# A change to a kernel

A Trainium2 kernel in Tile. Each change is traced through the code before it is run; then its result is given, and at the end why.

## The inputs

From the reference program:

~~~python
D_MODEL = 2048
BATCH = 1
SEQ = 1024
DEPTH = 1
HEAD_DIM = 128
N_Q_HEADS = 8
N_KV_HEADS = 2
GQA_GROUP = N_Q_HEADS // N_KV_HEADS
ATTN_WIDTH = N_Q_HEADS * HEAD_DIM
KV_WIDTH = N_KV_HEADS * HEAD_DIM
WINDOW = 128
BLOCK = 128
SPAN = BLOCK + 2 * WINDOW
N_BUCKETS = 32
MAX_DISTANCE = 128
POOL_SIZES = (2, 4, 8, 16)
N_POOL_GROUPS = len(POOL_SIZES)
POOL_WIDTH = D_MODEL // 2
POOL_GROUP_WIDTH = POOL_WIDTH // N_POOL_GROUPS
SPLIT_WIDTHS = (ATTN_WIDTH, KV_WIDTH, KV_WIDTH, ATTN_WIDTH, POOL_WIDTH, POOL_WIDTH)
SPLIT_POINTS = tuple(int(s) for s in np.cumsum(SPLIT_WIDTHS)[:-1])
IN_WIDTH = int(sum(SPLIT_WIDTHS))
N_BRANCHES = 2
EPS = 1e-6
NEG_INF = -1e30
kernel_name = "hybrid_swa_pool_gated_encoder"
_drawn_inputs = setup_inputs
def setup_inputs(seed: int = 0) -> dict:
    key = jax.random.key(seed)
    ks = jax.random.split(key, 18)
    D = D_MODEL
    nrm = lambda k, shape, s: jax.random.normal(k, shape, jnp.float32) * s
    return {
        "x": nrm(ks[0], (BATCH, SEQ, D), 1.0),
        "c": nrm(ks[1], (BATCH, D), 1.0),
        "rel_bias_table": nrm(ks[2], (N_BUCKETS, N_Q_HEADS), 0.5),
        "w_ada": nrm(ks[3], (DEPTH, D, 3 * D), 0.1 * D ** -0.5),
        "b_ada": nrm(ks[4], (DEPTH, 3 * D), 0.02),
        "pre_norm_g": 1.0 + nrm(ks[5], (DEPTH, D), 0.05),
        "post_norm_g": 1.0 + nrm(ks[6], (DEPTH, D), 0.05),
        "w_in": nrm(ks[7], (DEPTH, D, IN_WIDTH), D ** -0.5),
        "attn_sink": nrm(ks[8], (DEPTH, N_Q_HEADS), 0.5),
        "w_pool_group": nrm(ks[9], (DEPTH, N_POOL_GROUPS, POOL_GROUP_WIDTH, POOL_GROUP_WIDTH),
                            POOL_GROUP_WIDTH ** -0.5),
        "pool_scale": 1.0 + nrm(ks[10], (DEPTH, POOL_WIDTH), 0.1),
        "w_branch_attn": nrm(ks[11], (DEPTH, ATTN_WIDTH, D), ATTN_WIDTH ** -0.5),
        "w_branch_pool": nrm(ks[12], (DEPTH, POOL_WIDTH, D), POOL_WIDTH ** -0.5),
        "w_merge": nrm(ks[13], (DEPTH, D, N_BRANCHES * D), D ** -0.5),
        "b_merge": nrm(ks[14], (DEPTH, N_BRANCHES * D), 0.02),
        "w_out": nrm(ks[15], (DEPTH, D, D), D ** -0.5),
    }
def setup_inputs(seed=0):
    import zlib
    import numpy as np
    out = dict(_drawn_inputs(seed))
    spreads = {}
    factors = {'rel_bias_table': 8.0,
     'b_ada': 2.788,
     'pre_norm_g': 8.0,
     'post_norm_g': 8.0,
     'attn_sink': 8.0,
     'pool_scale': 8.0,
     'w_branch_attn': 5.722,
     'b_merge': 37.48}
    for name, (base, spread) in spreads.items():
        noise = np.random.default_rng([zlib.crc32(name.encode()), seed]).standard_normal(out[name].shape)
        drawn = base * np.exp(spread * noise) if base else spread * noise
        out[name] = __import__('jax').numpy.asarray(drawn.astype(out[name].dtype))
    for name, factor in factors.items():
        out[name] = (out[name] * factor).astype(out[name].dtype)
    return out
~~~

## The kernel

This version passes the check below. Parts that the changes do not touch are left out, as marked.

~~~python
import math
from collections import deque
from contextlib import ExitStack
import numpy as np
import concourse.bass as bass
import concourse.tile as tile
from concourse import mybir
from concourse.masks import make_identity
from concourse._compat import with_exitstack
F32 = mybir.dt.float32
F32R = mybir.dt.float32r
AF = mybir.ActivationFunctionType
# ... lines 13 to 16 left out
P = 128
S = 1024
D = 2048
KT = D // P
# ... lines 21 to 29 left out
COL_Q, COL_K, COL_V, COL_GA, COL_U, COL_GP = 0, 1024, 1280, 1536, 2560, 3584
HALF = KT // 2
SEEDED = ("z0", "z1")
MOVING = ("B11", "T3", "T2", "B21", "T4", "T1", "B22")
@with_exitstack
def encoder_layer(ctx: ExitStack, tc: tile.TileContext, x, c, table, w_ada, b_ada, pre_g,
# ... lines 36 to 42 left out
    def pool(name, bufs=1, **kw):
        return tc.tile_pool(name=name, bufs=bufs, reuse_waits="tile", **kw)
    const = ctx.enter_context(pool("const"))
    big = ctx.enter_context(pool("big", 56))
    wp = ctx.enter_context(pool("wpool"))
    dram = ctx.enter_context(tc.tile_pool(name="dram", bufs=1, space=DRAM))
    psum = ctx.enter_context(tc.tile_pool(name="psum", bufs=4, space=PSUM))
    cnt, pairs_, last_mm, last_lo, last_hi = [0], [0], [None], [None], [None]
    def uid(s):
        cnt[0] += 1
        return f"{s}_{cnt[0]}"
    def bank(tag, name="b"):
        return psum.tile([P, 512], F32, tag=tag, name=uid(name), bufs=1 if tag in SEEDED else 2)
    def slot(name, dt=F32R, shape=(P, 512)):
        return big.tile(list(shape), dt, tag="big", name=uid(name))
    def f32(ap):
        return ap.bitcast(F32)
    def split(hi, lo, src):
        last_hi[0] = nc.scalar.activation(hi, src, AF.Copy)
        return nc.vector.tensor_tensor(lo, src, f32(hi), ALU.subtract)
# ... lines 63 to 67 left out
    def add(o, a, b, eng=None):
        (eng or nc.vector).tensor_tensor(o, a, b, ALU.add)
    def sub(o, a, b, eng=None):
        (eng or nc.vector).tensor_tensor(o, a, b, ALU.subtract)
# ... lines 72 to 82 left out
    sc = const.tile([P, KT], F32, name="sc")
    modc = const.tile([P, 2, KT], F32, name="modc")
    rstd = const.tile([P, NB], F32, name="rstd")
    NIN = 4608
    KS = 4
    RAMP = 6
# ... lines 89 to 100 left out
    mt_d = {n: dram.tile([KS * P, 512], F32, name=f"mt_{n}") for n in ("T1", "T2", "T3", "T4")}
    def put(op, name, j, src):
        hi, lo = op[name][j] or (slot(f"{name}h"), slot(f"{name}l"))
        split(hi, lo, src)
        op[name][j] = (hi, lo)
    def new_op(n=4):
        return {m: [None] * n for m in MOVING}
    def pre_op(j, h1, h2, tmp):
        sub(h1[j][1], h1[j][1], h1[j][0])
        t2 = tmp()
        sub(t2, h2[j][1], h1[j][1])
        return t2
    def ktile(kh, j):
        return 2 * j + kh
    def load_raws(w, n0, row0, js):
        nj = len(js)
        r0 = row0 + ktile(0, js[0]) * P
        rows = w[r0:r0 + 2 * nj * P, n0:n0 + 256].rearrange("(j k p) n -> k p j n", k=2, p=P)
        if nj == 2:
            r = wp.tile([P, 2, 2, 256], F32, tag="raw", name=uid("raw"), bufs=4)
            halves = [r[:, 0], r[:, 1]]
        else:
            halves = [wp.tile([P, 4, 256], F32, tag="raw", name=uid("raw"), bufs=4) for _ in range(2)]
        for kh in range(2):
            load(halves[kh], rows[kh])
        return [[h[:, :, nt * P:(nt + 1) * P] for h in halves] for nt in range(2)]
    def load_parts(ev, part):
        parts = {}
        for blk in ("22", "21", "11", "12"):
            parts[blk] = ev.tile([P, 512], F32, tag="ev", name=uid("part"))
            load(parts[blk], part(blk))
        return parts
    def strassen(w, n0, row0, js, op, finish, part=None, raws=None, swap=False):
        nj = len(js)
        raws = raws or fetched.popleft()
        (a11, a12), (a21, a22) = raws
        parts = load_parts(evs[0], part) if callable(part) else part
        def prep(src):
            hi = wp.tile([P, nj, P], F32R, tag="whi", name=uid("whi"), bufs=4)
            lo = wp.tile([P, nj, P], F32R, tag="wlo", name=uid("wlo"), bufs=4)
            last_lo[0] = split(hi, lo, src)
            return hi, lo
        def product(wts, mov, ps, fresh=False):
            hi, lo = wts
            for n, (w_, m_) in enumerate(((hi, 0), (hi, 1), (lo, 0))):
                for i, j in enumerate(js):
                    last_mm[0] = nc.tensor.matmul(ps, w_[:, i], op[mov][j][m_],
                                                  start=fresh and i == 0 and n == 0,
                                                  stop=i == nj - 1 and n == 2, skip_group_check=True)
        def new(name):
            return evs[0].tile([P, 512], F32, tag="ev", name=uid(name))
        def read(name, blk, ps):
            t = new(name)
            if part is None or name == "u2":
                nc.scalar.activation(t, ps, AF.Copy)
                ps = t
            if part is not None:
                add(t, ps, parts[blk])
            return t
        def result(blk, ps):
            if part is None:
                finish(blk, ps, None, new("c"))
            else:
                finish(blk, ps, parts[blk], parts[blk])
        pairs_[0] += 1
        bx, bz, bv = bank("mm", "X"), bank(SEEDED[pairs_[0] % 2], "Z"), bank("mm", "V")
        product(prep(a11), "B11", bx, True)
        nc.scalar.activation(bz, bx, AF.Copy)
        yield
        s3 = wp.tile([P, nj, P], F32, tag="ws", name=uid("ws"))
        sub(s3, a11, a21)
        product(prep(s3), "T3", bv, True)
        p7 = read("p7", "22", bv)
        yield
        add(a21, a21, a22)
        sub(a11, a21, a11)
        product(prep(a11), "T2", bz)
        u2 = read("u2", "21", bz)
        yield
        product(prep(a12), "B21", bx)
        result("11", bx)
        sub(a12, a12, a11)
        yield
        def t4():
            product(prep(a22), "T4", bv)
            finish("21", bv, u2, u2)
        def t1():
            product(prep(a21), "T1", bz)
            u4 = new("u4")
            nc.scalar.activation(u4, bz, AF.Copy)
            add(p7, p7, u4)
            finish("22", None, None, p7)
        for f in (t1, t4) if swap else (t4, t1):
            f()
            yield
        product(prep(a12), "B22", bz)
        result("12", bz)
        yield
    def block(d, n0):
        def at(blk):
            r0 = n0 + (P if blk[0] == "2" else 0)
            s0 = 512 if blk[1] == "2" else 0
            return d[r0:r0 + P, s0:s0 + 512]
        return at
    def to_dram(dst):
        def finish(blk, ps, addend, res):
            if ps is not None and addend is None:
                nc.scalar.activation(res, ps, AF.Copy)
            elif ps is not None:
                add(res, ps, addend)
            store(dst(blk), res)
        return finish
    late, evs, fetched, wanted_w = [], [None], deque(), deque()
    def fetch_weights():
        if wanted_w:
            fetched.append(load_raws(*wanted_w.popleft(), range(4)))
    def flush():
        if late:
            next(late.pop())
    def run(gen, side=None, every=(0, 2, 4, 6), at=None, then=None, ahead=True):
        for i in range(7):
            if i == 2:
                flush()
            else:
                next(gen)
            for f in (then or {}).get(i, ()):
                f()
            if i == 3 and ahead:
                fetch_weights()
            if at and i == at[0]:
                at[1]()
            if side and i in every:
                placed(side.popleft())
        late.append(gen)
    def weight_of(n0):
        return (w_in, n0) if n0 < NIN else (w_merge, n0 - NIN)
# ... lines 237 to 241 left out
    evs[0] = ev = ev_ctx.enter_context(pool("ev1", 9, side="right"))
    early = ExitStack()
    ep = early.enter_context(pool("early", side="right"))
    rows = ev.tile([P, 512], F32, tag="ev", name="rows")[0:104, 0:P]
    for r0, src in ((0, c[0]), (16, b_ada[0, 0:D]), (32, b_ada[0, D:2 * D]),
                    (48, pre_g[0]), (64, b_merge[0]), (96, pool_scale[0])):
        n = src.shape[0] // P
        side_load(rows[r0:r0 + n, :], src.rearrange("(r p) -> r p", p=P))
# ... lines 250 to 252 left out
    pr = bank("at")
    nc.tensor.transpose(pr[:, 0:104], rows, ident[0:104, 0:104])
    nc.vector.tensor_copy(cols, pr[:, 0:104])
    nc.scalar.activation(sc, cols[:, 0:16], AF.Silu)
    scz = xa2.tile([P, KT, 32], F32, name="scz")
    nc.vector.memset(scz, 0.0)
    nc.vector.tensor_copy(scz[:, :, 0], sc)
    XT = [rp.tile([P, HALF, 512], F32, name=f"XT{s}") for s in range(2)]
    xts = {}
    def fetch_rows_of_x(s):
        for si in range(4 * s, 4 * s + 4):
            for q in range(4):
                xts[si, q] = slot("xt", F32)
                (nc.scalar.dma_start if si < 2 and q % 2 else load)(xts[si, q], x[si * P:(si + 1) * P, q * 512:(q + 1) * 512])
    junk = [bank("at", "junk") for _ in range(2)]
    def norm_rows(si):
        ssq = ep.tile([P, 8], F32, tag="ssq", name=f"ssq{si}", bufs=4)
        for q in range(4):
            xt = xts[si, q]
            if q % 2 == 0:
                nc.scalar.activation(junk[0], xt, AF.Square, accum_out=ssq[:, q:q + 1])
            else:
                nc.vector.scalar_tensor_tensor(junk[1], xt, 1.0, xt, op0=ALU.mult, op1=ALU.mult,
                                               accum_out=ssq[:, q:q + 1])
        nc.vector.tensor_reduce(ssq[:, 4:5], ssq[:, 0:4], op=ALU.add, axis=AX.X)
        nc.scalar.activation(ssq[:, 5:6], ssq[:, 4:5], AF.Sqrt, bias=eps_t, scale=1.0 / D)
        nc.vector.reciprocal(rstd[:, si:si + 1], ssq[:, 5:6])
        for q in range(2):
            xt = xts[si, q]
            if q == 0:
                nc.vector.tensor_scalar(xt, xt, rstd[:, si:si + 1], None, op0=ALU.mult)
            else:
                nc.scalar.activation(xt, xt, AF.Copy, scale=rstd[:, si:si + 1])
            pt = bank(("mm", SEEDED[si % 2])[q], "XT1")
            for j in range(4):
                nc.tensor.transpose(pt[:, j * P:(j + 1) * P], xt[:, j * P:(j + 1) * P], ident)
            dst = XT[si // 4][:, 4 * q:4 * q + 4, (si % 4) * P:(si % 4 + 1) * P]
            src = pt.rearrange("p (k t) -> p k t", k=4)
            if q == 0:
                nc.vector.tensor_copy(dst, src)
            else:
                nc.scalar.activation(dst, src, AF.Copy)
    def ada_cols(kc, m, g, n=512):
        return w_ada[kc * P:(kc + 1) * P, g * D + m * n:g * D + (m + 1) * n]
    last_pm = [None]
    def mod_columns(m, acc, n=512):
        nk = n // P
        pm = bank("at", "PM")
        for g in range(2):
            for k in range(nk):
                last_pm[0] = nc.tensor.matmul(pm[:, nk * g + k:nk * g + k + 1],
                                              acc[:, g, k * P:(k + 1) * P], ones, start=True, stop=True)
        ks = slice(nk * m, nk * m + nk)
        add(modc[:, :, ks], pm[:, 0:2 * nk].rearrange("p (g k) -> p g k", g=2),
            cols[:, 16:48].rearrange("p (g k) -> p g k", g=2)[:, :, ks])
        nc.vector.scalar_tensor_tensor(modc[:, 1, ks], modc[:, 1, ks], 1.0,
                                       cols[:, 48 + nk * m:48 + nk * m + nk], op0=ALU.add, op1=ALU.mult)
    def new_acc():
        return xa2.tile([P, 2, 512], F32, tag="acc", name=uid("acc"))
    def ada_slots(m, queue):
        tiles = []
        for kc in range(KT):
            tiles.append(slot("ada", F32, (P, 2, 256)))
            queue(tiles[kc], w_ada[kc * P:(kc + 1) * P, 0:2 * D].rearrange("p (g n) -> p g n", g=2)
                  [:, :, m * 256:(m + 1) * 256])
        return tiles
    def modulation(m, tiles):
        pv = []
        def step(b):
            if b == 0:
                pv.extend(bank("sc", "GEMV")[:, 0:256] for _ in range(2))
            with ExitStack() as order:
                order.enter_context(tc.manual_schedule(engines={mybir.EngineType.PE}))
                for g in range(2):
                    for kc in range(4 * b, 4 * b + 4):
                        r = kc % 4 * 32
                        nc.tensor.matmul(pv[g][r:r + 32, :], scz[:, kc, :], tiles[kc][:, g], start=b == 0,
                                         stop=b == 3, tile_position=(0, r))
            if b == 3:
                acc = new_acc()[:, :, 0:256]
                nc.scalar.activation(acc[:, 0], pv[0], AF.Copy)
                nc.vector.tensor_copy(acc[:, 1], pv[1])
                mod_columns(m, acc, 256)
        return [lambda b=b: step(b) for b in range(4)]
    def modulation_steps(m):
        st_ = {}
        def step(kc):
            if kc == 0:
                st_["acc"] = new_acc()
            if kc == KT:
                mod_columns(m, st_["acc"])
                return
            acc = st_["acc"]
            at = xa.tile([P, 2, 512], F32, tag="xa", name=uid("ada"))
            for g in range(2):
                side_load(at[:, g], ada_cols(kc, m, g))
            if kc == 0:
                nc.vector.tensor_scalar(acc, at, sc[:, 0:1], None, op0=ALU.mult)
            else:
                nc.vector.scalar_tensor_tensor(acc, at, sc[:, kc:kc + 1], acc, op0=ALU.mult, op1=ALU.add)
        return [lambda kc=kc: step(kc) for kc in range(KT + 1)]
    def modulate(eng, t, k):
        a, b = modc[:, 1, k:k + 1], modc[:, 0, k:k + 1]
        if eng is nc.scalar:
            eng.activation(t, t, AF.Identity, scale=a, bias=b)
        else:
            eng.tensor_scalar(t, t, a, b, op0=ALU.mult, op1=ALU.add)
    op = new_op()
    PAIRS = (NIN + 2 * D) // 256
    ORDER = ([COL_K, COL_V] + [b + i * 256 for i in range(4) for b in (COL_Q, COL_GA)]
             + [b + i * 256 for i in range(4) for b in (COL_U, COL_GP)]
             + [NIN + i * 256 for i in range(16)])
    def claim(js):
        for j in js:
            for name in MOVING:
# ... lines 368 to 392 stand in the diff
            s_()
    fetch_rows_of_x(0)
    fetch_rows_of_x(1)
    ada = [ada_slots(0, load)]
# ... lines 397 to 418 stand in the diff
        for n, f in enumerate(modulation(m, ada[m])):
            side[g0 + (m - 1) * n] = f
        for n, f in enumerate(fill_steps(m)):
            side[f0 + 2 * n] = f
    def ramp_pair(jj, i, parts, at):
        w, n0 = weight_of(ORDER[i])
        dst = block(part_d, ORDER[i]) if jj else block(ramp_d[i], 0)
# ... lines 426 to 433 stand in the diff
    parts = {}
    for i in range(RAMP):
        ramp_pair(0, i, None, (4, lambda: parts.update({0: load_parts(ev, block(ramp_d[0], 0))}))
                  if i == RAMP - 1 else None)
    assert not side
    ramp.close()
    pev = ramp.enter_context(pool("rampev", 6))
    for i in range(RAMP):
        ramp_pair(1, i, parts[i], (3, lambda i=i: parts.update({i + 1: load_parts(pev, block(ramp_d[i + 1], 0))}))
                  if i < RAMP - 1 else None)
    flush()
    ramp.close()
    xa = mid.enter_context(pool("xa", 5))
    i = RAMP
    def pass1(n, side, every=(0, 2, 4, 6), then=None):
        nonlocal i
        for m in range(n):
            w, n0 = weight_of(ORDER[i])
            run(strassen(w, n0, 0, range(4), op, to_dram(block(part_d, ORDER[i]))),
                side, every, None, then if m == n - 1 else None)
            i += 1
    gate_ctx = ExitStack()
    gp = gate_ctx.enter_context(pool("gatep"))
    gacc = gp.tile([P, D], F32, name="gacc")
    def gate_step(kc, q):
        qs = slice(q * 1024, (q + 1) * 1024)
        at = xa.tile([P, 1024], F32, tag="xa", name=uid("gada"))
        side_load(at, w_ada[kc * P:(kc + 1) * P, 2 * D + q * 1024:2 * D + (q + 1) * 1024])
        if kc == 0:
            nc.vector.tensor_scalar(gacc[:, qs], at, sc[:, 0:1], None, op0=ALU.mult)
        else:
            nc.vector.scalar_tensor_tensor(gacc[:, qs], at, sc[:, kc:kc + 1], gacc[:, qs],
                                           op0=ALU.mult, op1=ALU.add)
    tab = gp.tile([33, NH], F32, name="tab")
    lines = {}
    def fetch_lines():
        nc.gpsimd.memset(tab, 1.0)
        side_load(tab[0:32, :], table)
        lines["oh"] = ev.tile([P, 512], F32, tag="ev", name="oh")[0:33, :]
        side_load(lines["oh"], onehot)
    def bias_lines():
        oh = lines["oh"]
        pb = bank("sc")
        nc.tensor.matmul(pb[0:NH, :], tab, oh, start=True, stop=True)
        bl = ev.tile([P, 512], F32, tag="ev", name="bl")[0:NH, :]
        nc.scalar.activation(bl, pb[0:NH, :], AF.Copy)
# ... lines 480 to 484 left out
    def gate_columns():
        pg = bank("at")
# ... lines 487 to 489 left out
    def gate_row():
        pt = bank("at")
        nc.tensor.transpose(pt[0:KT, 0:P], gcol, ident)
        add(grow[:, 2], pt[0:KT, 0:P], grow[:, 0])
# ... lines 494 to 498 left out
    def weight_sums(n, tile_):
        q, j = n // 4, n % 4
        r0, n0 = (q // 2 * 8 + 2 * j) * P, q % 2 * 512
        t = [[tile_() for _ in range(2)] for _ in range(2)]
        for k in range(2):
            for h_ in range(2):
                side_load(t[k][h_], w_out[r0 + k * P:r0 + (k + 1) * P, h_ * 1024 + n0:h_ * 1024 + n0 + 512])
        def sums():
            (a11, a21), (a12, a22) = t
            sub(a21, a11, a21)
            sub(a22, a22, a21)
            add(a11, a11, a22)
            sub(a12, a12, a22)
            for n, s_ in enumerate((a11, a21, a12, a22)):
                side_store(ws_d[q][j * P:(j + 1) * P, n * 512:(n + 1) * 512], s_)
        return sums
    def with_sums(steps, first, stride, ns, tile_):
        got = {}
        def begin(f, n):
            got[n] = weight_sums(n, tile_)
            f()
        def end(f, n):
            f()
            got.pop(n)()
        for i_, n in enumerate(ns):
            a, b = first + i_ * stride, first + i_ * stride + 3
            steps[a] = lambda f=steps[a], n=n: begin(f, n)
# ... lines 526 to 528 left out
    steps += [lambda kc=kc, q=q: gate_step(kc, q) for q in range(2) for kc in range(KT)]
# ... lines 530 to 535 left out
    side = deque(with_sums(steps, 14, 6, range(9), in_ring))
    side.extend((gate_columns, gate_row))
    side.insert(9, bias_lines)
    side[3] = lambda f=side[3]: (f(), fetch_gate_row(), fetch_lines())
# ... lines 540 to 545 left out
    evs[0] = ev = ev_ctx.enter_context(pool("ev1b", 6, side="right"))
    mid = ExitStack()
    sp = mid.enter_context(pool("src"))
    H = [sp.tile([P, HALF, 512], F32, name=f"H{s}") for s in range(2)]
    h = {HALF + k: [H[s][:, k] for s in range(2)] for k in range(HALF)}
    def x_tile():
        return sp.tile([P, 512], F32, tag="xt2", name=uid("xt"), bufs=8)
# ... lines 553 to 557 left out
    def turn_x(si, q, xt):
        with tc.issue_after(last_hi[0].ins):
            nc.scalar.activation(xt, xt, AF.Copy, scale=rstd[:, si:si + 1])
        pt = bank("sc")
        for j in range(4):
            nc.tensor.transpose(pt[:, j * P:(j + 1) * P], xt[:, j * P:(j + 1) * P], ident)
        nc.scalar.activation(H[si // 4][:, 4 * q:4 * q + 4, (si % 4) * P:(si % 4 + 1) * P],
                             pt.rearrange("p (k t) -> p k t", k=4), AF.Copy)
    held, AHEAD = {}, 5
    def x_step(n):
        if n < 2 * NB:
            held[n] = fetch_x(n // 2, n % 2)
        if n >= AHEAD:
            turn_x((n - AHEAD) // 2, n % 2 ^ AHEAD % 2, held.pop(n - AHEAD))
    steps = [lambda n=n: x_step(n) for n in range(2 * NB + AHEAD)]
    steps += [lambda k=k, s=s: modulate((nc.scalar, nc.vector)[s], h[k][s], k) for k in h for s in range(2)]
    h1, h2 = ({j: h[HALF + ktile(kh, j)] for j in range(4)} for kh in range(2))
    t2 = {}
    def pre(j):
        t2[j] = pre_op(j, h1, h2, x_tile)
    steps += [lambda j=j: pre(j) for j in range(4)]
    every = (0, 1, 3, 4, 6)
    steps += [lambda: None] * (len(every) * (PAIRS - i) - len(steps))
    side = deque(with_sums(steps, 2 * NB + 1, 4, range(9, 16), x_tile))
    def put_all(o, name, h1, h2, t2):
        for j in range(4):
            src = {"B11": h1[j][0], "T3": h1[j][0], "T2": t2[j], "B21": h2[j][0], "T4": h2[j][0],
                   "T1": h1[j][1], "B22": h2[j][1]}[name]
            put(o, name, j, src)
            if name == "B11":
                sub(h1[j][0], t2[j], h1[j][0])
            elif name == "B21":
                sub(h2[j][0], h2[j][0], t2[j])
    def refill(*h):
        o = new_op()
        part_of = lambda *names: [lambda n=n: put_all(o, n, *h) for n in names]
        return o, {4: part_of("B11")}, part_of("T3", "T2"), {0: part_of("B21"), 1: part_of("T4"),
                                                             3: part_of("T1"), 5: part_of("B22")}
    op2, ahead, before, among = refill(h1, h2, t2)
    pass1(PAIRS - i, side, every, ahead)
    assert not side
    all_of(before)
    op = op2
    pidx = [0]
    side = deque()
    def next_pair(every=(0, 1, 3, 4, 6), then=None):
        n = ORDER[pidx[0]]
        w, n0 = weight_of(n)
        run(strassen(w, n0, HALF * P, range(4), op, to_dram(block(proj_d, n)),
                     block(part_d, n)), side, every, None, then)
        pidx[0] += 1
    next_pair(then=among)
    mid.close()
    for _ in range(3):
        next_pair()
    with pool("attn") as ap:
        kv = {}
        def take_kv(kvh, what, halves=(0, 1)):
            if 0 in halves:
                kv[what] = tuple(ap.tile([P, S], F32R, tag=what + n, name=uid(what)) for n in ("hi", "lo"))
            hi, lo = kv[what]
            col = (COL_K if what == "k" else COL_V) + kvh * P
            for s in halves:
                sl = slice(s * 512, (s + 1) * 512)
                raw = ap.tile([P, 512], F32, tag="raw", name=uid("kvr"), bufs=2)
                load(raw, proj_d[col:col + P, sl])
                src = raw
                if what == "v":
                    src = bank("at")
                    for j in range(4):
                        nc.tensor.transpose(src[:, j * P:(j + 1) * P], raw[:, j * P:(j + 1) * P], ident)
                split(hi[:, sl], lo[:, sl], src)
        qraw, q, bt, g, pr, pv = {}, {}, {}, {}, {}, {}
        LAG_T, LAG_V = 1, 2
        UNITS = [(hp, j) for hp in range(NH // 2) for j in range(NB)]
        def fetch_q(u):
            hp, j = UNITS[u]
            for e in range(2):
# ... lines 636 to 639 left out
                qraw[e] = ap.tile([P, 512], F32, tag="raw", name=uid("qr"), bufs=2)
                load(qraw[e], proj_d[COL_Q + h * P:COL_Q + (h + 1) * P, j * P:j * P + 512])
        def split_q(e):
            hi = ap.tile([P, 512], F32R, tag=f"qhi{e}", name=uid("qhi"))
            lo = ap.tile([P, 512], F32R, tag=f"qlo{e}", name=uid("qlo"))
            nc.scalar.activation(hi, qraw[e], AF.Copy, scale=P ** -0.5)
            nc.vector.scalar_tensor_tensor(lo, qraw[e], P ** -0.5, f32(hi), op0=ALU.mult, op1=ALU.subtract)
            q[e] = hi, lo
# ... lines 648 to 657 left out
        def scores(u, e):
# ... lines 659 to 663 left out
            sps = bank("sc", "SCORE")[:, 0:n * P]
# ... lines 665 to 667 left out
            p = ap.tile([P, SPAN], F32, tag="p", name=uid("p"), bufs=3)[:, 0:n * P]
            m = ap.tile([P, 4], F32, tag="m", name=uid("m"), bufs=4)
            off = P if j == 0 else 0
            nc.vector.tensor_tensor_reduce(out=p, in0=sps, in1=bt[e][:, off:off + n * P],
                                           scale=-1.0, scalar=nsink_t[:, h:h + 1], op0=ALU.add,
                                           op1=ALU.min, accum_out=m[:, 1:2])
            nc.scalar.activation(p, p, AF.Exp, bias=m[:, 1:2], scale=-1.0, accum_out=m[:, 2:3])
            nc.scalar.activation(m[:, 3:4], sink_t[:, h:h + 1], AF.Exp, bias=m[:, 1:2])
            add(m[:, 2:3], m[:, 2:3], m[:, 3:4])
            nc.vector.reciprocal(m[:, 3:4], m[:, 2:3])
            nc.scalar.activation(p, p, AF.Copy, scale=m[:, 3:4])
            pr[u, e] = p
        def turn(u, e):
            _, n = blk(UNITS[u][1])
            if e == 0:
                pv[u] = [ap.tile([P, 3, 2, P], F32R, tag=f"pp{i}", name=uid("pp")) for i in range(2)]
            p = pr.pop((u, e))
            pt = bank("at", "PT")
            for i in range(n):
                nc.tensor.transpose(pt[:, i * P:(i + 1) * P], p[:, i * P:(i + 1) * P], ident)
            split(pv[u][0][:, 0:n, e], pv[u][1][:, 0:n, e], pt[:, 0:n * P].rearrange("p (b q) -> p b q", b=n))
        def values(u):
            hp, j = UNITS[u]
            b0, n = blk(j)
            (vhi, vlo), (phi, plo) = kv["v"], pv.pop(u)
            po = bank("at", "PV")[:, 0:2 * P]
# ... lines 694 to 730 left out
        while side:
            next_pair()
    PAD = 8
    with pool("pool") as pp:
        pooled, sil = {}, {}
        def window(g, w, j):
# ... lines 737 to 743 left out
            while n < w:
                nxt = pp.tile([P, S + 2 * PAD], F32, tag="win", name=f"win{i}_{n}", bufs=2)
                d0, d1 = (1, 0) if n == 1 else (n // 2, n // 2)
                lo_, hi_ = lo_ + d0, hi_ - d1
                add(nxt[:, lo_:hi_], cur[:, lo_ - d0:hi_ - d0], cur[:, lo_ + d1:hi_ + d1])
# ... lines 749 to 756 left out
            hi = pp.tile([P, S], F32R, tag="phi", name=f"phi{i}", bufs=2)
            lo = pp.tile([P, S], F32R, tag="plo", name=f"plo{i}", bufs=2)
            split(hi, lo, win)
            pooled[i] = (hi, lo)
        wg = {}
        def mix(g, j):
            i = 2 * g + j
            if j == 0:
# ... lines 765 to 768 left out
                split(gh, gl, raw)
# ... lines 770 to 775 left out
            for s in range(2):
                sl = slice(s * 512, (s + 1) * 512)
                ps = bank("at")
                for k in range(2):
                    hi, lo = pooled[2 * g + k]
                    nc.tensor.matmul(ps, gh[:, k, wn], hi[:, sl], start=k == 0, stop=False)
                    nc.tensor.matmul(ps, gh[:, k, wn], lo[:, sl], start=False, stop=False)
                    nc.tensor.matmul(ps, gl[:, k, wn], hi[:, sl], start=False, stop=k == 1)
                nc.vector.scalar_tensor_tensor(sg[:, sl], ps, cols[:, 96 + i:97 + i], sg[:, sl],
                                               op0=ALU.mult, op1=ALU.mult)
            store(yp_d[i * P:(i + 1) * P, :], sg)
        for g, w in enumerate(POOLS):
            for j in range(2):
                side.append(lambda g=g, w=w, j=j: window(g, w, j))
            for j in range(2):
                side.append(lambda g=g, j=j: mix(g, j))
        while side:
            next_pair((2, 5))
    ysrc = ExitStack()
    sp = ysrc.enter_context(pool("ysrc"))
    def y_steps(yd, store_to):
        def get(k, s):
            t = sp.tile([P, 512], F32, tag="y", name=uid("y"), bufs=16)
            load(t, yd[k * P:(k + 1) * P, s * 512:(s + 1) * 512])
            h1, h2, _ = store_to
            (h1, h2)[k % 2].setdefault(k // 2, []).append(t)
        def pre(j):
            h1, h2, t2 = store_to
            t2[j] = pre_op(j, h1, h2, lambda: sp.tile([P, 512], F32, tag="tf", name=uid("tf"), bufs=4))
        return [lambda k=k, s=s: get(k, s) for k in range(8) for s in range(2)] + \
# ... lines 806 to 813 stand in the diff
        o = new_op()
        fill = lambda n: [lambda: put_all(o, n, *h)]
        return o, {4: fill("B11"), 5: fill("T3"), 6: fill("T2")}, fill("B21") + fill("T4") + fill("T1") + fill("B22")
    op2, ahead, before = early_fill(*ys[0])
    next_pair(then=ahead)
    flush()
    ev_ctx.close()
    ev_ctx = ExitStack()
    evs[0] = ev = ev_ctx.enter_context(pool("ev3", 6, side="right"))
    for b, w in enumerate((w_ba, w_bp)):
        op = op2
        all_of(before)
        if b == 0:
            side.extend(y_steps(yp_d, ys[1]))
        else:
            ysrc.close()
            ev_ctx.close()
            ev_ctx = ExitStack()
            evs[0] = ev = ctx.enter_context(pool("ev4", 4, side="right"))
            mr = ctx.enter_context(pool("mraw", 4 * KS, side="right"))
            m_t, mt2 = {}, []
            for _ in range(2):
                t = mr.tile([P, 2, 512], F32, tag="raw2", name=uid("mt"), bufs=2)
                mt2 += [t[:, 0], t[:, 1]]
            op_m = new_op(KS)
            def merged_sums(j):
                sub(m_t[2 * j, 1], m_t[2 * j, 1], m_t[2 * j, 0])
                sub(mt2[j], m_t[2 * j + 1, 1], m_t[2 * j, 1])
        gates = {}
        def fetch_gate(i, blk, b=b):
            gt = ev.tile([P, 512], F32, tag="gt", name=uid("gt"), bufs=4)
# ... lines 845 to 849 left out
        for _ in range(4):
            fetch_gate(*wanted.popleft())
        for i in range(8):
            def finish(blk, ps, addend, res, gates=gates, i=i, b=b):
                gt = gates.pop((i, blk))
                if ps is not None and addend is None:
                    nc.vector.tensor_tensor(res, ps, gt, ALU.mult)
                else:
                    if ps is not None:
                        add(res, ps, addend)
                    nc.vector.tensor_tensor(res, res, gt, ALU.mult)
                if b == 0:
                    store(block(mp_d, i * 256)(blk), res)
                else:
                    if i < KS:
                        dst = mr.tile([P, 512], F32, tag="mraw", name=uid("mr"))
                        m_t[2 * i + (blk[0] == "2"), int(blk[1]) - 1] = dst
                    else:
                        dst = ev.tile([P, 512], F32, tag="pv", name=uid("pv"), bufs=2)
                    load(dst, block(mp_d, i * 256)(blk))
                    add(dst, dst, res)
                    if i >= KS:
                        store(block(m_d, i * 256)(blk), dst)
                    elif blk == "12":
                        merged_sums(i)
                if wanted:
                    fetch_gate(*wanted.popleft())
            if b == 1 and i == 7:
                side.extend([lambda: None] * 3)
                side.extend(lambda j=j: put(op_m, "B11", j, m_t[2 * j, 0]) for j in range(KS))
            ahead = None
            if b == 0 and i == 7:
                op2, ahead, before = early_fill(*ys[1])
            run(strassen(w, i * 256, 0, range(4), op, finish), side,
                (0, 2, 4) if b == 0 else range(7), None, ahead)
# ... lines 885 to 889 left out
    PRODUCTS = (("B11", "a11"), ("T2", "s2"), ("B21", "a12"), ("T3", "s3"), ("T1", "s1"), ("T4", "a22"),
                ("B22", "s4"))
    BLOCKS = (0, 1, 3, 2)
    ORDERS = [PRODUCTS] * 3 + [tuple(PRODUCTS[n] for n in (0, 2, 1, 3, 5, 4, 6))]
    SUMS = ("s1", "s3", "s4", "s2")
    SETS = (("sc", "sc", "at", "at"), ("mm", "mm", *SEEDED))
    queue = deque((q, w) for n, q in enumerate(BLOCKS) for _, w in ORDERS[n])
    loaded, ready = deque(), deque()
    def load_wo():
# ... lines 899 to 901 left out
        tiles = []
        for g in range(0, KS, 2):
            r = wp.tile([P, 2, 512], F32, tag="raw", name=uid("wr"), bufs=4)
            if name[0] == "a":
                r0, n0 = (q // 2 * 8 + 2 * g) * P, (int(name[1]) - 1) * 1024 + q % 2 * 512
                load(r, w_out[r0:r0 + 4 * P, n0:n0 + 512]
# ... lines 908 to 911 left out
            tiles += [r[:, 0], r[:, 1]]
        loaded.append(tiles)
    def prep_wo():
        if not loaded:
            return
        ws = []
        for src in loaded.popleft():
            if len(queue) + len(loaded) == 1:
                hi, lo = slot("whi"), slot("wlo")
            else:
                hi = wp.tile([P, 512], F32R, tag="whi", name=uid("whi"), bufs=4)
                lo = wp.tile([P, 512], F32R, tag="wlo", name=uid("wlo"), bufs=4)
            split(hi, lo, src)
            ws.append((hi, lo))
        ready.append(ws)
    def product(mov, banks, fresh, by_rows=False, prepare=True):
        ws = ready.popleft()
# ... lines 929 to 931 left out
        for t, j in order:
            hi, lo = op[mov][j]
            wh, wl = ws[j]
            ts_ = slice(t * P, (t + 1) * P)
            for n, (m_, w_) in enumerate(((hi, wh), (hi, wl), (lo, wh))):
                nc.tensor.matmul(banks[t], m_[:, ts_], w_, start=fresh and j == 0 and n == 0,
                                 stop=j == KS - 1 and n == 2, skip_group_check=True)
        if prepare:
            prep_wo()
    def four(tag, bufs=4):
        return [ev.tile([P, 512], F32, tag=tag, name=uid(tag), bufs=bufs) for _ in range(4)]
    def at_rows(d, blk, t, i):
        r0, n0 = (int(blk[1]) - 1) * 512 + t * P, (int(blk[0]) - 1) * (d.shape[1] // 2) + i * 512
        return d[r0:r0 + P, n0:n0 + 512]
    def out_sums(i, banks, fetch_op, keep=None):
        bx, bz = banks
        def tiles(tag):
            return four(tag) if keep is None else [mslot("po") for _ in range(4)]
# ... lines 950 to 954 left out
        def copied(name, ps):
            for t in range(4):
                r = ev.tile([P, 512], F32, tag="pv", name=uid("c"), bufs=2) if keep is None else mslot("po")
                nc.scalar.activation(r, ps[t], AF.Copy)
                done(name, t, r)
        def summed(name, r, ps):
            for t in range(4):
                add(r[t], ps[t], r[t])
                done(name, t, r[t])
        product("B11", bx, True)
        for t in range(4):
            nc.scalar.activation(bz[t], bx[t], AF.Copy)
        fetch_op(0)
        product("T2", bz, False)
        u2 = tiles("ev")
        for t in range(4):
            nc.scalar.activation(u2[t], bz[t], AF.Copy)
        fetch_op(1)
        product("B21", bx, False)
        copied("11", bx)
        fetch_op(2)
        product("T3", bz, False)
        u3 = tiles("gt")
        for t in range(4):
            nc.scalar.activation(u3[t], bz[t], AF.Copy)
        fetch_op(3)
        product("T1", bx, True)
        summed("22", u3, bx)
        fetch_op(4)
        product("T4", bz, False)
        copied("21", bz)
        fetch_op(5)
        product("B22", bx, False)
        summed("12", u2, bx)
        fetch_op(6)
    def put_first(n):
        if n == 0:
            for j in range(KS):
                put(op, "B21", j, m_t[2 * j + 1, 0])
# ... lines 994 to 998 left out
    def later_sums(j):
        b = [[mslot("lm") for _ in range(2)] for _ in range(2)]
        t2 = mslot("lt")
# ... lines 1002 to 1052 left out
        junk = ev.tile([P, 512], F32, tag="pv", name=uid("jk"), bufs=2)
# ... lines 1054 to 1065 left out
    def opening(banks, r12, then):
        bx, bz = banks
        product("B11", bx, True)
        for t in range(4):
            nc.scalar.activation(bz[t], bx[t], AF.Copy)
        then()
        product("T2", bz, False)
        seeded(bz, r12)
        product("B21", bx, False)
    def ev_tile(tag):
        return ev.tile([P, 512], F32, tag=tag, name=uid("po"), bufs=4)
    bx, bz = new_banks(2)
# ... lines 1078 to 1105 left out
    bx, bz = new_banks(3)
# ... lines 1107 to 1188 left out
~~~

## The check

Each version is built for the chip and then run in the instruction-level simulator with its race detector on. The run must end, and the outputs must be finite and agree with the reference within bounds. A version can fail by a data race, a semaphore race, a deadlock, NaN or inf, wrong values, a read of memory that it has not written, or a refusal by the build. The simulator fills memory that was never written with NaN and refuses most reads of bytes that still belong to an earlier tile. Tile gives a tile its slot at its first write; tiles of one tag take their slots in the order in which the code first writes them, while other ready work may be reordered; a deadlock over slots is found when the kernel is built.

## Change 1, to the kernel above

~~~diff
--- before.py
+++ after.py
@@ -368,25 +368,31 @@
                 op[name][j] = slot(f"{name}h"), slot(f"{name}l")
                 for t in op[name][j]:
                     nc.gpsimd.memset(f32(t)[:, 0:1], 0.0)
+    def tiles_of(j):
+        return [[XT[s][:, ktile(kh, j)] for s in range(2)] for kh in range(2)]
+    def difference(j):
+        (b11, b12), _ = tiles_of(j)
+        sub(b12, b12, b11)
     def fill_steps(j):
-        (b11, b12), (b21, b22) = [[XT[s][:, ktile(kh, j)] for s in range(2)] for kh in range(2)]
+        (b11, b12), (b21, b22) = tiles_of(j)
         k1, k2 = ktile(0, j), ktile(1, j)
         t2 = []
         def begin():
-            modulate(nc.scalar, b11, k1)
+            modulate(nc.vector, b11, k1)
+            nc.scalar.activation(b12, b12, AF.Copy, scale=modc[:, 1, k1:k1 + 1])
+            modulate(nc.vector, b22, k2)
             put(op, "B11", j, b11)
-            modulate(nc.vector, b12, k1)
-            modulate(nc.vector, b22, k2)
-            modulate(nc.scalar, b21, k2)
         def sums():
             t2.append(rp.tile([P, 512], F32, tag="tf", name=uid("tf"), bufs=2))
-            sub(b12, b12, b11)
             sub(t2[0], b22, b12)
             sub(b11, t2[0], b11)
+        def third():
+            modulate(nc.scalar, b21, k2)
+            put(op, "T2", j, t2[0])
         def fourth():
             put(op, "B21", j, b21)
             sub(b21, b21, t2[0])
-        return [begin, sums, lambda: put(op, "T3", j, b11), lambda: put(op, "T2", j, t2[0]), fourth,
+        return [begin, sums, lambda: put(op, "T3", j, b11), third, fourth,
                 lambda: put(op, "T4", j, b21), lambda: put(op, "T1", j, b12), lambda: put(op, "B22", j, b22)]
     def all_of(steps):
         for s_ in steps:
@@ -397,22 +403,104 @@
     for si in range(NB):
         norm_rows(si)
     early.close()
+    difference(0)
     claim((0,))
+    raws = [load_raws(*weight_of(ORDER[0]), 0, (0, 1))]
     ada.append(ada_slots(1, load))
     claim((1,))
-    raws = [load_raws(*weight_of(ORDER[i]), 0, (0, 1)) for i in range(3)]
+    raws += [load_raws(*weight_of(ORDER[i]), 0, (0, 1)) for i in (1, 2)]
     mark = const.tile([P, 1], F32, name="mark")
     come = ada[1][KT - 3][:, 0, 0:1]
     with tc.issue_after(nc.gpsimd.tensor_tensor(mark, come, come, ALU.add).ins):
         ada += [ada_slots(m, side_load) for m in (2, 3)]
-    for m in range(2):
-        all_of(modulation(m, ada[m]))
-        if m == 1:
-            with tc.issue_after(last_pm[0].ins):
-                for tag in SEEDED * 5:
-                    hi = op["B11"][0][0]
-                    nc.tensor.matmul(bank(tag, "OPEN"), hi[:, 0:P], hi, start=True, stop=True)
-        all_of(fill_steps(m))
+    all_of(modulation(0, ada[0]))
+    all_of(fill_steps(0))
+    for j in (1, 2, 3):
+        difference(j)
+    def opening_pair(finish):
+        (a11, a12), (a21, a22) = raws[0]
+        def prep(src):
+            hi = wp.tile([P, 2, P], F32R, tag="whi", name=uid("whi"), bufs=4)
+            lo = wp.tile([P, 2, P], F32R, tag="wlo", name=uid("wlo"), bufs=4)
+            last_lo[0] = split(hi, lo, src)
+            return hi, lo
+        def prep_slot(src):
+            t = slot("wf")
+            hi, lo = (t[:, k * 256:(k + 1) * 256].rearrange("p (j n) -> p j n", j=2) for k in range(2))
+            split(hi, lo, src)
+            return hi, lo
+        def third(wts, mov, ps, j, start=False, stop=False):
+            hi, lo = wts
+            for n, (w_, m_) in enumerate(((hi, 0), (hi, 1), (lo, 0))):
+                last_mm[0] = nc.tensor.matmul(ps, w_[:, j], op[mov][j][m_], start=start and n == 0,
+                                              stop=stop and n == 2, skip_group_check=True)
+        pairs_[0] += 1
+        bx, bz, bv = bank("mm", "X"), bank(SEEDED[pairs_[0] % 2], "Z"), bank("mm", "V")
+        bw = bank(SEEDED[1 - pairs_[0] % 2], "W")
+        wts = {"B11": prep(a11)}
+        s3 = wp.tile([P, 2, P], F32, tag="ws", name=uid("ws"))
+        sub(s3, a11, a21)
+        wts["T3"] = prep(s3)
+        add(a21, a21, a22)
+        sub(a11, a21, a11)
+        wts["T2"] = prep(a11)
+        wts["B21"] = prep(a12)
+        sub(a12, a12, a11)
+        for name, src in (("T4", a22), ("T1", a21), ("B22", a12)):
+            wts[name] = prep_slot(src)
+        m1, f1 = modulation(1, ada[1]), fill_steps(1)
+        with tc.manual_schedule(engines={mybir.EngineType.PE}):
+            m1[0]()
+            third(wts["B11"], "B11", bx, 0, True)
+            m1[1]()
+            third(wts["T3"], "T3", bv, 0, True)
+            third(wts["T2"], "T2", bz, 0, True)
+            third(wts["B21"], "B21", bw, 0, True)
+            m1[2]()
+            m1[3]()
+            for _ in range(6):
+                hi = op["B11"][0][0]
+                nc.tensor.matmul(bank("sc", "OPEN"), hi[:, 0:P], hi, start=True, stop=True)
+        f1[0]()
+        third(wts["B11"], "B11", bx, 1, stop=True)
+        c11 = ev.tile([P, 512], F32, tag="ev", name=uid("c"))
+        nc.scalar.activation(c11, bx, AF.Copy)
+        f1[1]()
+        add(bz, bz, c11)
+        yield
+        f1[2]()
+        third(wts["T3"], "T3", bv, 1)
+        p7 = ev.tile([P, 512], F32, tag="ev", name=uid("p7"))
+        nc.scalar.activation(p7, bv, AF.Copy)
+        yield
+        f1[3]()
+        third(wts["T2"], "T2", bz, 1)
+        u2 = ev.tile([P, 512], F32, tag="ev", name=uid("u2"))
+        nc.scalar.activation(u2, bz, AF.Copy)
+        yield
+        f1[4]()
+        third(wts["B21"], "B21", bw, 1, stop=True)
+        finish("11", bw, c11, c11)
+        yield
+        f1[5]()
+        third(wts["T4"], "T4", bv, 0)
+        third(wts["T4"], "T4", bv, 1, stop=True)
+        finish("21", bv, u2, u2)
+        yield
+        f1[6]()
+        third(wts["T1"], "T1", bz, 0)
+        third(wts["T1"], "T1", bz, 1)
+        u4 = ev.tile([P, 512], F32, tag="ev", name=uid("u4"))
+        nc.scalar.activation(u4, bz, AF.Copy)
+        add(p7, p7, u4)
+        finish("22", None, None, p7)
+        yield
+        f1[7]()
+        third(wts["B22"], "B22", bz, 0)
+        third(wts["B22"], "B22", bz, 1, stop=True)
+        c12 = ev.tile([P, 512], F32, tag="ev", name=uid("c"))
+        finish("12", bz, None, c12)
+        yield
     claim((2, 3))
     side = deque([lambda: None] * (7 * RAMP))
     for m, g0, f0 in ((2, 10, 14), (3, 19, 27)):
@@ -426,8 +514,8 @@
         ahead = jj * RAMP + i + 3
         if ahead < 2 * RAMP:
             raws.append(load_raws(*weight_of(ORDER[ahead % RAMP]), 0, ((0, 1), (2, 3))[ahead // RAMP]))
-        run(strassen(w, n0, 0, (2 * jj, 2 * jj + 1), op, to_dram(dst), parts, raws[jj * RAMP + i]),
-            side, range(7), at, ahead=jj * RAMP + i == 2 * RAMP - 1)
+        run(strassen(w, n0, 0, (2 * jj, 2 * jj + 1), op, to_dram(dst), parts, raws[jj * RAMP + i])
+            if jj + i else opening_pair(to_dram(dst)), side, range(7), at, ahead=jj * RAMP + i == 2 * RAMP - 1)
     wanted_w.extend((*weight_of(n0), 0) for n0 in ORDER[RAMP:])
     wanted_w.extend((*weight_of(n0), HALF * P) for n0 in ORDER)
     wanted_w.extend((w, n * 256, 0) for w in (w_ba, w_bp) for n in range(8))
@@ -806,8 +894,9 @@
             [lambda j=j: pre(j) for j in range(4)]
     ys = [({}, {}, {}), ({}, {}, {})]
     side.extend(y_steps(ya_d, ys[0]))
+    print("pairs left", PAIRS - pidx[0])
     while side:
-        next_pair(range(7))
+        next_pair((0, 1, 3, 4, 6))
     while pidx[0] < PAIRS - 1:
         next_pair()
     def early_fill(*h):
~~~

### Trace

1. Hunks in order.
 - Hunk 1: adds `tiles_of` and `difference`. `fill_steps` now takes b12 as a pre-subtracted tile scaled by `modc[:, 1, k1]`, and b21 is modulated later, in `third`.
 - Hunk 2: `difference(0)` comes before `claim((0,))`, and the load of `raws[0]` moves earlier. `modulation(1)` and `fill_steps(1)` leave the straight-line code for a new generator, `opening_pair`. The new generator uses tags `whi`, `wlo`, `ws`, `ev`, banks `mm`, `sc` and both `SEEDED`, and three tiles `slot("wf")` in tag `big`.
 - Hunk 3: `run` gets `opening_pair` instead of `strassen` when `jj + i` is 0.
 - Hunk 4: a build-time print, and `every` becomes `(0, 1, 3, 4, 6)` while y tiles are fetched.

2. Algebra of hunk 1. Before, b12 became (a·x12+b) − (a·x11+b) = a(x12−x11). Now `sub(b12, b12, b11)` acts on unmodulated rows and the activation scales by a, which gives the same value. `difference(j)` must run before b11 is modulated. For j=0 it precedes `fill_steps(0)`. For j=1, 2, 3 the loop stands before `opening_pair` is run and before the side steps of m=2, 3. XT k-tiles 0 to 7 are all written by `norm_rows`. Closed by `for j in (1, 2, 3): difference(j)`.

3. The later modulation of b21. `sums` reads b22, b12 and b11 only, so b21 is not needed there. `third` modulates it and `fourth` reads it for `put(op, "B21", ...)`. The steps run in that order, so this closes.

4. Arithmetic of the opening pair.
 - `bx` gets B11 for j=0 (start) and j=1, and is copied to `c11`.
 - `bz` holds T2 for j=0 with start=True, then `add(bz, bz, c11)`, then T2 for j=1 without start. The Trainium skill's PSUM page says VectorE writes leave `has_written` alone, so the bits set by the first T2 matmul still stand and the later matmul adds.
 - The VectorE add has one PSUM input and one SBUF input and an fp32 output, which is legal.
 - `bw` holds B21, and block 11 = bw + c11. Block 21 = bv(T3+T4) + u2. Block 22 = p7 + u4. Block 12 = bz after T1 and B22. These match `strassen`'s sums with s1 = a21+a22, s2 = s1−a11, s4 = a12−s2. Closed.

5. Weight tiles. `prep` is called four times (B11, T3, T2, B21), taking four of the four `whi` and four `wlo` buffers. No wait arises inside the pair. The other three products use `prep_slot`: `t = slot("wf")`, a [P, 512] tile halved into hi (256 columns) and lo (256 columns), each viewed as 2×128. The shapes agree with `src`, which is [P, 2, 128], so shape and dtype close.

6. Do three `wf` tiles fit in tag `big`? The pool is `pool("big", 56)`. `claim(js)` allocates, for each j, each of the 7 names in `MOVING` and a hi/lo pair, and writes each at once with `nc.gpsimd.memset(f32(t)[:, 0:1], 0.0)`. That is 14 slots for one j, and 4·14 = 56 for j=0..3. The operand therefore owns every slot of the tag while all four j are live. The order in which `wf` is first written relative to `claim((2, 3))` decides the matter.

7. Code order. `opening_pair` contains `yield`, so the body does not run at its definition or when the call is made, but at the first `next(gen)` in `run`. The call stands in `ramp_pair`, which is defined after `claim((2, 3))` and first called in the loop `for i in range(RAMP): ramp_pair(0, i, ...)`. The first writes in tag `big` therefore come in this order:
 - 32 `xt`, 16 `ada` (m=0), 14 claim(0), 16 `ada` (m=1), 14 claim(1), 16+16 `ada` (m=2, 3).
 - 28 for claim(2, 3).
 - 3 `wf`.

8. Can the slots before `wf` drain? The `xt` tiles and `ada` m=0 are released after `norm_rows` and `modulation(0)`. The `ada` tiles of m=1 end with `m1[3]()`. Those of m=2 end in side steps 10 to 13, and those of m=3 in 19, 21, 23, 25. For claim(2, 3): 28 + 16 (m=3) leaves 12 slots once m=2 is done, and the last 2 tiles wait for m=3. The outstanding modulations do not read `wf`, so by data alone they could free slots, and all 56 claim tiles could be placed. That much was also needed before the change.

9. The first `wf` tile is then the 57th live tile. Which claim tile can be released for it? A tile's release depends on all its accessors. `op[name][j]` of j=0 is read by every ramp pair with jj=0, and then by each `pass1` pair: `run(strassen(w, n0, 0, range(4), op, ...))` loops over all four j. The tiles of j=2, 3 are likewise read in jj=1 and all `pass1` pairs. Even B11, the earliest product, has its last read in the final `pass1` pair. Its slots are reused only by the refill into `op2`.

10. Could the final `pass1` pair run before `wf` is written? It needs the `mm` banks, of which there are 2 in total, taken in the order of first write. The opening's V bank `bv` is read and written by `third(wts["T4"], "T4", bv, 0)`, which needs `wts["T4"]`, which is `wf`. Until that matmul is done, `bv` is not released. The second pair may take the bank of `bx`, but its own V bank must wait for `bv`. So no later pair finishes, the final `pass1` reads never happen, and no claim tile is released. The circle is: `wf` write → release of a claim tile → last `pass1` reads → bank `mm` → T4 of the opening → `wf` write.

11. A further wait belongs to the same circle. `raws[0]` is read by `prep_slot` for a22, a21 and a12, and `raw` has 4 buffers. Loads beyond the fourth wait for one of these buffers: `raws[0]` keeps one, and the later pairs, which read the others, wait as in step 10, so later weights do not arrive either. Reordering of ready work cannot help, because first writes within tag `big` keep code order and `wf` stands after the claims.

12. Is there an escape if `wf` lands before the claims? In the former kernel every `slot` call before the ramp was straight-line. Here only the call inside the generator is late, and `claim((2, 3))` is unchanged context below the `def`. Nothing printed moves it. The count stays 57 against 56.

13. Remaining places.
 - The `sc` banks: two for GEMV, then six OPEN banks in turn after pv is read by `acc` copies. They are in program order and close.
 - The nested `manual_schedule` for PE, opened around `m1[0]()` which opens its own: whether the builder accepts nesting is not shown, and no verdict rests on it.
 - Tag `ev` holds c11, p7, u2, u4, c12: five of 9.
 - Hunk 4 runs five side steps a pair instead of seven. Whether enough pairs remain before `PAIRS - 1` depends on how many are already spent, which is not settled here. It lies far after the circle.

14. Weighing. Values, bits and operands of the opening pair hold. The three `wf` tiles ask for a slot in a tag whose 56 slots are all held by the claimed operands until the end of pass 1, and pass 1 cannot progress without them. This is certain on every schedule and is found when the kernel is built. The forecast is a deadlock over slots.

Verdict before the run: it deadlocks (chance of passing: 4 in 100).

### Result

The version deadlocked.

~~~text
DeadlockException: Deadlock detected!
Tile raw_212_893 (needed by I-894, InstDMACopy from kernel.py::125) is waiting for a slot of tag 'raw' of pool 'wpool' (bufs=4); all of that tag's slots are held by raw_113_505, raw_114_508, raw_180_714, raw_82_442.
Tile V_215_898 (needed by I-916, InstMatmult from kernel.py::147) is waiting for a slot of tag 'mm' of pool 'psum' (bufs=2); all of that tag's slots are held by V_183_719, X_213_896.
Tile ws_271_1197 (needed by I-1198, InstTensorTensor from kernel.py::71) is waiting for a slot of tag 'ws' of pool 'wpool' (bufs=1); all of that tag's slots are held by ws_244_1067.
Tile whi_245_1069 (needed by I-1071, InstActivation from kernel.py::61) is waiting for a slot of tag 'whi' of pool 'wpool' (bufs=4); all of that tag's slots are held by whi_219_912, whi_231_987, whi_233_1010, whi_242_1051.
Tile T2h_156_666 (needed by I-668, InstMemset from kernel.py::370) is waiting for a slot of tag 'big' of pool 'big' (bufs=56); all of that tag's slots are held by B11h_152_658, B11h_68_414, B11h_99_477, B11l_100_478, B11l_153_659, B11l_69_415, B21h_105_489, B21h_74_426, B21l_106_490, B21l_75_427, B22h_111_501, B22h_80_438, B22l_112_502, B22l_81_439, T1h_109_497, T1h_78_434, T1l_110_498, T1l_79_435, T2h_103_485, T2h_72_422, T2l_104_486, T2l_73_423, T3h_101_481, T3h_154_662, T3h_70_418, T3l_102_482, T3l_155_663, T3l_71_419, T4h_107_493, T4h_76_430, T4l_108_494, T4l_77_431, ada_123_529, ada_124_5 [cut]
If the tiles on a line above must be live at the same time, raise bufs= for their tag or give some of them another tag.
  line 1274, in kernel: with tile.TileContext(nc) as tc:
~~~

## Trying a fix

Steps 6 to 10 found it. The three `wf` tiles queue behind `T2h_156_666`, a tile of `claim((2, 3))`, in tag `big` of 56. `V_183_719` is the opening pair's `bv`, kept by its T4 product, and `V_215_898` waits for it. The `wf` slots must be taken before the late claims.

~~~diff
--- before.py
+++ after.py
@@ -409,4 +409,7 @@
     ada.append(ada_slots(1, load))
     claim((1,))
+    spare_w = deque(slot("wf") for _ in range(3))
+    for t in spare_w:
+        nc.gpsimd.memset(f32(t)[:, 0:1], 0.0)
     raws += [load_raws(*weight_of(ORDER[i]), 0, (0, 1)) for i in (1, 2)]
     mark = const.tile([P, 1], F32, name="mark")
@@ -426,5 +429,5 @@
             return hi, lo
         def prep_slot(src):
-            t = slot("wf")
+            t = spare_w.popleft()
             hi, lo = (t[:, k * 256:(k + 1) * 256].rearrange("p (j n) -> p j n", j=2) for k in range(2))
             split(hi, lo, src)
~~~

The three tiles are first written after `claim((1,))`: 28 claimed, 16 `ada` and 3 make 47 of 56. With m=1 done, 25 of the 32 later `ada` tiles fit, all of m=2 among them. The opening's T4, T1 and B22 then free the three slots for the remaining tiles and claims. The main risk is a fault that the deadlock hid, such as an ordering edge in the nested `manual_schedule`; the counts themselves close. Chance of passing: 82 in 100.

The patched version passed the check.

The run bears out the cause, since the patch only moves the first writes of the three `wf` tiles ahead of the later `ada` tiles and claims. The counts in the forecast follow from the code; the pass alone does not show them. Besides the three slots, the remaining 7 `ada` tiles and 28 claims also need the slots that modulations 2 and 3 free. The run also clears the nested `manual_schedule` for the check, since the patched version keeps both blocks; it was not run on a chip. The patch cures the fault for the check and keeps all of the change. It gives up some room for early loads: 9 instead of 12 of the later `ada` tiles fit beside m=1. No other printed place needs mending.

## Why change 1 failed

Tile gives a slot at the first write and keeps the first writes of a tag in the order of the code; this is Tile's stated behaviour. A tile that early work needs must therefore not wait, itself or behind the tiles ahead of it, for slots that only later work frees which itself waits for that early work. Before the change the first pair took all its weights from `wpool`, and `put` reused the claimed tiles, so no printed product of the ramp waited for a new slot of `big` behind the claims.

On a chip. The build stops while the instructions are being ordered, so no program exists and nothing reaches a chip.

The trace in hindsight. Steps 6 and 7 found the deciding order, and step 10 names the bank that the second pair waits for. Step 8 is false where it says "the last 2 tiles wait for m=3": with 28 claims and 16 `ada` held, 12 slots remain for 28 claims, so 16 wait. Its "all 56 claim tiles could be placed" is false in this version too: 32 were placed. The "57th live tile" of step 9 was not reached; the stop came at the fifth of the last 28 claims, with 24 `ada` tiles held. Why modulation 2 had not read the rest is not shown; an ordering edge on TensorE behind the second pair's T4 product is likely, but the helper `placed`, which would add it, is in the lines left out. The longer circle through the last `pass1` reads would follow even without such an edge (not run). Step 14 is false where it says that the claimed operands hold all 56 slots: at the stop they held 32. Step 11's `raw` wait is confirmed by the message. Step 13's doubt about the nested `manual_schedule` is settled for the check, as the patched version keeps the nesting and passed. So is its doubt about the pairs left for hunk 4, which the patched version also keeps.

To carry over. When a change takes extra slots of a tag, for example inside a late generator, list the first writes of that tag in code order. Check that every tile ahead of a new one, and the new one itself, can get its slot without work that needs that new one.
